# A change to a kernel

A Trainium2 kernel in raw Bass. Each change is traced through the code before it is run; then its result is given, and at the end why.

## The inputs

From the reference program:

~~~python
D_MODEL = 1024
BATCH = 1
SEQ = 512
DEPTH = 2
DEC_BATCH = 8
DEC_SEQ = 8
PAST_LEN = 256
PAGE_SIZE = 128
N_HEADS_A = 8
HEAD_DIM_A = 64
WIDTH_A = N_HEADS_A * HEAD_DIM_A
Q_BLOCK = 128
WIDTH_B = 512
N_BLOCKS_B = 8
BLOCK_B = WIDTH_B // N_BLOCKS_B
CONV_B = 4
LRU_C = 8.0
WIDTH_C = 512
CONV_C = 3
N_BRANCH = 3
FFN_HIDDEN = 2816
RMS_EPS = 1e-6
IN_SIZES = (WIDTH_A, WIDTH_A, WIDTH_A, N_HEADS_A, WIDTH_B, WIDTH_B, WIDTH_C, WIDTH_C, WIDTH_C, N_BRANCH * D_MODEL)
N_IN = 3 * WIDTH_A + N_HEADS_A + 2 * WIDTH_B + 3 * WIDTH_C + N_BRANCH * D_MODEL
N_MIX = WIDTH_A + WIDTH_B + WIDTH_C
kernel_name = 'fox_rglru_shortconv_macaron_step'
~~~

The reference program's inputs, by name, type and shape:

~~~text
x_prompt: float32 [1, 512, 1024]
x_sample: float32 [8, 8, 1024]
cache_k: float32 [20, 2, 128, 8, 64]
cache_v: float32 [20, 2, 128, 8, 64]
cache_logf: float32 [20, 2, 128, 8]
state_lru_h: float32 [8, 2, 512]
state_lru_conv: float32 [8, 2, 3, 512]
state_sc_conv: float32 [8, 2, 2, 512]
page_table: int32 [8, 2]
ffn1_norm: float32 [2, 1024]
ffn1_w_in: float32 [2, 1024, 5632]
ffn1_w_out: float32 [2, 2816, 1024]
mix_norm: float32 [2, 1024]
w_in: float32 [2, 1024, 7176]
b_forget: float32 [2, 8]
q_norm: float32 [2, 64]
k_norm: float32 [2, 64]
lru_conv_w: float32 [2, 4, 512]
lru_conv_b: float32 [2, 512]
lru_wa: float32 [2, 8, 64, 64]
lru_ba: float32 [2, 512]
lru_wx: float32 [2, 8, 64, 64]
lru_bx: float32 [2, 512]
lru_lambda: float32 [2, 512]
sc_conv_w: float32 [2, 3, 512]
w_branch: float32 [2, 1536, 1024]
w_out: float32 [2, 1024, 1024]
ffn2_norm: float32 [2, 1024]
ffn2_w_in: float32 [2, 1024, 5632]
ffn2_w_out: float32 [2, 2816, 1024]
~~~

## The kernel

This version passes the check below. Parts that the changes do not touch are left out, as marked.

~~~python
from contextlib import ExitStack
import concourse.bass as bass
import numpy as np
from concourse import mybir
F32 = mybir.dt.float32
F32R = mybir.dt.float32r
BF16 = mybir.dt.bfloat16
I32 = mybir.dt.int32
ALU = mybir.AluOpType
ACT = mybir.ActivationFunctionType
AX = mybir.AxisListType
P = 128
D = 1024
KD = D // P
DEPTH = 2
SEQ = 512
QB = SEQ // P
SB, ST = 8, 8
NS = SB * ST
N = SEQ + NS
HF = N // 2
H, HD = 8, 64
PAIRS = H // 2
WID = 512
FFN = 2816
EPS = 1e-6
PAGE = 128
NPG = 2
PAST = NPG * PAGE
N_IN = 3 * WID + H + 2 * WID + 3 * WID + 3 * D
COL_Q, COL_K, COL_V, COL_F = 0, WID, 2 * WID, 3 * WID
COL_BX = COL_F + H
COL_BY, COL_SB, COL_SC, COL_SX, COL_G = (COL_BX + WID * n for n in range(1, 6))
CONV_B, CONV_C = 4, 3
HB_, HC_ = CONV_B - 1, CONV_C - 1
STEP_B, STEP_C = HB_ + ST, HC_ + ST
UB, UC = HB_ + SEQ + SB * STEP_B, HC_ + SEQ + SB * STEP_C
XB, XCW = UB - HB_, UC - HC_
SB0, SC0 = HB_ + SEQ, HC_ + SEQ
R_CW, R_CB, R_BA, R_BX, R_LAM, R_SW, R_H0, R_CS, R_SS, NR = 0, 4, 5, 6, 7, 8, 11, 19, 43, 59
O_HP, O_CP, O_SP, O_HS, O_CS, O_SS, NO = 0, 1, 4, 6, 14, 38, 54
C_ID, C_ONE, C_BONE, C_IND, C_MREP, C_REP, C_SEL, C_M12 = 0, 128, 256, 384, 896, 960, 1088, 1104
C_KEEP = 1106
C_MD, C_MS = C_KEEP, C_KEEP + P
NCONST = C_KEEP + 2 * P
NEG = -1e30
F_W = 2 * H
X_LOADS, IN_LOADS = 3, 21
class Stage:
    def __init__(self, plan, steps, units, tiles):
        assert steps == 1 or (units % 2 == 0 and tiles % 4 == 0)
        self.steps, self.units, self.tiles = steps, units, tiles
        self.first_unit, self.first_tile = plan["units"], plan["tiles"]
        plan["units"] += steps * units
        plan["tiles"] += steps * tiles
        self.plan = plan
    def slot(self, k):
        return (self.first_tile + k) % 4
    def turn(self, k, layer, step=0):
        whole = self.plan["layer_tiles"] // 4
        return layer * whole + step * (self.tiles // 4) + (self.plan["before"] + self.first_tile + k) // 4
    def unit(self, k, layer, step=0):
        return layer * self.plan["layer_units"] + step * self.units + self.first_unit + k
    def unit_slot(self, k):
        return (self.first_unit + k) % 2
AHEAD = 3
PRE_TILES = 12
def make_plan():
    plan = {"units": 0, "tiles": 0, "before": PRE_TILES, "layer_tiles": 0, "layer_units": 0}
    s = {}
    def ffn(name):
        s[name + "norm"] = Stage(plan, 1, 0, 1)
        s[name] = []
        for pairs in (4, 4, 3):
            s[name].append((Stage(plan, pairs, 2, 4), Stage(plan, 2, 2, 4), 2 * pairs))
    ffn("ffn1")
    s["mixnorm"] = Stage(plan, 1, 0, 1)
    s["fv"] = Stage(plan, 1, 2, 8)
    s["pair"] = Stage(plan, PAIRS, 4, 24)
    s["state"] = Stage(plan, 1, 0, 1)
    s["merge"] = Stage(plan, 4, 6, 12)
    s["out"] = Stage(plan, 2, 2, 4)
    ffn("ffn2")
    plan["tiles_used"] = plan["tiles"]
    plan["tiles"] += -plan["tiles"] % 4
    plan["layer_tiles"], plan["layer_units"] = plan["tiles"], plan["units"]
    assert plan["units"] % 2 == 0
    return s, plan
def sequences(buf, first, step, at, n):
    return buf[:, first:first + SB * step].rearrange("p (s c) -> p s c", c=step)[:, :, at:at + n]
def one_each(buf, at):
    return buf[:, SB0:SB0 + SB * STEP_B].rearrange("p (s c) -> p s c", c=STEP_B)[:, :, at]
def build(nc, t_in, t_out):
    S, plan = make_plan()
    with ExitStack() as ctx:
        ctx.enter_context(nc.allow_non_contiguous_dma(reason="one value per partition: forget biases"))
        def sem(name):
            return ctx.enter_context(nc.semaphore(name))
        def sb(name, shape, dt=F32, where=ctx):
            return where.enter_context(nc.sbuf_tensor(name, shape, dt))
        ps = [ctx.enter_context(nc.psum_tensor(f"ps{i}", [P, 2, 512], F32)) for i in range(4)]
        x = sb("x", [P, KD, N])
        hh = sb("hh", [P, KD, N], F32R)
        hl = sb("hl", [P, KD, N], F32R)
        wraw = sb("wraw", [P, 2, KD * 256])
        whi = sb("whi", [P, 2, KD * P], F32R)
        wlo = sb("wlo", [P, 2, KD * P], F32R)
        const = sb("const", [P, C_KEEP])
        identb = sb("identb", [P, P], BF16)
        maskd = sb("maskd", [P, P], BF16)
        masks = sb("masks", [P, P], BF16)
        par_all = sb("par_all", [P, DEPTH, 4 * NR])
        gains = sb("gains", [P, DEPTH + 1, 26])
# ... lines 114 to 123 left out
        wfl = sb("wfl", [P, KD * F_W + P - F_W], F32R)
# ... lines 125 to 131 left out
            ah = sb("ah", [P, 8, N], F32R, m)
            al = sb("al", [P, 8, N], F32R, m)
# ... lines 134 to 176 left out
            ml = sb("ml", [P, KD, N], F32R, m)
        x_loaded = sem("x_loaded")
        in_loaded, pages_loaded = sem("in_loaded"), sem("pages_loaded")
        unit_loaded = [sem(f"unit_loaded{i}") for i in range(2)]
        hi_ready, lo_ready = sem("hi_ready"), sem("lo_ready")
        filled = [sem(f"filled{i}") for i in range(4)]
        freed = [sem(f"freed{i}") for i in range(4)]
# ... lines 184 to 189 left out
        wf_loaded, wf_hi, wf_ready = sem("wf_loaded"), sem("wf_hi"), sem("wf_ready")
# ... lines 191 to 203 left out
        def wait_apart(eng, what, value):
            if not isinstance(value, int):
                value = eng.snap(value)
                eng.compute_val(value)
            eng.wait_ge(pre_done, 1)
            eng.wait_ge(what, value)
        def cols(k):
            return ps[k][:, :, 0:HF]
        def chunk(buf, at):
            return buf[:, bass.ds(at, 1), :].rearrange("p a n -> p (a n)")
        def norm_gain(L, at):
            return gains[:, bass.ds(L, 1), bass.ds(at, 1)].rearrange("p l n -> p (l n)")
        def two(ap):
            return ap.rearrange("p (b n) -> p b n", b=2)
        def raw_tile(u, j, rowwise=False):
            if rowwise:
                return wraw[:, u, j * 4 * P:(j + 1) * 4 * P].rearrange("p (k c) -> p k c", c=P)
            return wraw[:, u, :].rearrange("p (k c) -> p k c", c=256)[:, :, j * P:(j + 1) * P]
        def split_tile(buf, j, rowwise=False):
            n = 4 if rowwise else KD
            return buf[:, j, 0:n * P].rearrange("p (k c) -> p k c", c=P)
        def ahead(st, k):
            k2 = k + 2
            rowwise = st is S["pair"] and k2 in (6, 7)
            return k2 // 2, k2 % 2, rowwise
        block = ctx.enter_context(nc.Block())
        @block.sync
        def _(sp):
            sp.dma_start(const[:, :], t_in["const_table"][:, 0:C_KEEP]).then_inc(x_loaded, 16)
            sp.dma_start(xin[:, 0:4, :], t_in["x_prompt"].rearrange("a (b p) d -> p (a b) d", p=P)).then_inc(x_loaded, 16)
            sp.dma_start(xin[0:NS, 4, :], t_in["x_sample"].rearrange("s t d -> (s t) d")).then_inc(x_loaded, 16)
            for n, name in enumerate(("ffn1_norm", "mix_norm", "ffn2_norm")):
                sp.dma_start(rowsg[8 * n:8 * n + 8, :, :], t_in[name].rearrange("l (k p) -> k l p", p=P)).then_inc(in_loaded, 16)
            for n, name in enumerate(("q_norm", "k_norm")):
                for e in range(2):
# ... lines 239 to 241 left out
            for name, r in (("lru_conv_b", R_CB), ("lru_ba", R_BA), ("lru_bx", R_BX), ("lru_lambda", R_LAM)):
                sp.dma_start(rows[r:r + 1, :, :], t_in[name].rearrange("(a l) n -> a l n", a=1)).then_inc(in_loaded, 16)
            sp.dma_start(rows[R_H0:R_H0 + SB, :, :], t_in["state_lru_h"]).then_inc(in_loaded, 16)
            for name, r, n in (("state_lru_conv", R_CS, HB_), ("state_sc_conv", R_SS, HC_)):
                for l in range(DEPTH):
                    sp.dma_start(rows[r:r + n * SB, l, :], t_in[name][:, l, :, :]).then_inc(in_loaded, 16)
            for e in range(2):
                sp.dma_start(bfor[H * e:H * (e + 1), :], t_in["b_forget"].rearrange("l h -> h l")).then_inc(in_loaded, 16)
            sp.dma_start(cmask[:, :], t_in["const_table"][:, C_KEEP:NCONST]).then_inc(in_loaded, 16)
            sp.dma_start(pages[:], t_in["page_table"].rearrange("s g -> (s g)").rearrange("(a n) -> a n", a=1)).then_inc(pages_loaded, 16)
            def load(st, k, L, i, *parts):
                n = st.unit(k, L, i)
                u = st.unit_slot(k)
                sp.wait_ge(lo_ready, n * 2 - 2 + AHEAD)
                at = 0
                for name, k0, kc, c0, nc_ in parts:
                    src = t_in[name].rearrange("l (k p) n -> l p k n", p=P)[bass.ds(L, 1), :, k0:k0 + kc, bass.ds(c0, nc_)]
                    width = sum(q[4] for q in parts)
                    dst = wraw[:, u, 0:KD * width].rearrange("p (k c) -> p k c", c=width)[:, 0:kc, at:at + nc_]
                    sp.dma_start(dst, src.rearrange("l p k n -> p (l k) n")).then_inc(unit_loaded[u], 32 // len(parts))
                    at += nc_
            def ffn(name, L):
                w1, w2 = name + "_w_in", name + "_w_out"
                done = 0
                for st_in, st_out, kc in S[name]:
                    with sp.Fori(0, st_in.steps) as i:
                        load(st_in, 0, L, i, (w1, 0, KD, i * 256 + done * P, 256))
                        load(st_in, 1, L, i, (w1, 0, KD, i * 256 + (done * P + FFN), 256))
                    with sp.Fori(0, 2) as i:
                        for k in range(2):
                            load(st_out, k, L, i, (w2, done, kc, i * 512 + 256 * k, 256))
                    if name == "ffn1" and done == 0:
                        past_forgets(L)
                    done += kc
            def past_forgets(L):
                norm = S["ffn1norm"]
                wait_apart(sp, filled[norm.slot(0)], norm.turn(0, L) + 1)
                sp.wait_ge(pages_loaded, 16)
                for s in range(SB):
                    for g in range(NPG):
                        page = sp.value_load(pages[0:1, s * NPG + g:s * NPG + g + 1], min_val=0, max_val=t_in["cache_k"].shape[0] - 1)
                        src = t_in["cache_logf"][bass.ds(page, 1), bass.ds(L, 1), :, :].rearrange("a b t h -> (a b t) h")
                        sp.dma_start(lfp[:, g, s * H:(s + 1) * H], src).then_inc(lfp_loaded, 16)
            with sp.Fori(0, DEPTH) as L:
                sp.wait_ge(wf_ready, L + 1)
                for e in range(2):
                    src = t_in["w_in"].rearrange("l (k p) n -> l p k n", p=P)[bass.ds(L, 1), :, :, COL_F:COL_F + H]
                    sp.dma_start(wfr[:, :, H * e:H * (e + 1)], src.rearrange("l p k n -> p (l k) n")).then_inc(wf_loaded, 16)
                ffn("ffn1", L)
                fv = S["fv"]
                for k in range(2):
                    load(fv, k, L, 0, ("w_in", 0, KD, COL_V + 256 * k, 256))
                pr = S["pair"]
                with sp.Fori(0, PAIRS) as p:
                    def pages_of(name):
                        for s in range(SB):
                            for g in range(NPG):
                                page = sp.value_load(pages[0:1, s * NPG + g:s * NPG + g + 1], min_val=0, max_val=t_in["cache_k"].shape[0] - 1)
                                src = t_in[name].rearrange("a l t h d -> a l t (h d)")[bass.ds(page, 1), bass.ds(L, 1), :, bass.ds(p * P, P)]
                                sp.dma_start(kv[:, s * NPG + g, :], src.rearrange("a b t n -> (a b t) n")).then_inc(kv_loaded, 16)
                    load(pr, 0, L, p, ("w_in", 0, KD, p * P + COL_Q, P), ("w_in", 0, KD, p * P + COL_K, P))
                    load(pr, 1, L, p, ("w_in", 0, KD, p * P + COL_BX, P), ("w_in", 0, KD, p * P + COL_BY, P))
                    load(pr, 2, L, p, ("w_in", 0, KD, p * P + COL_SC, P), ("w_in", 0, KD, p * P + COL_SX, P))
                    wait_apart(sp, filled[pr.slot(21)], pr.turn(21, L, p) - 5)
                    for j, name in enumerate(("lru_wa", "lru_wx")):
                        for e in range(2):
                            src = t_in[name][bass.ds(L, 1), bass.ds(p * 2 + e, 1), :, :].rearrange("a b i j -> (a b i) j")
                            sp.dma_start(wab[HD * e:HD * (e + 1), j, HD * e:HD * (e + 1)], src).then_inc(wab_loaded, 16)
                    pages_of("cache_k")
                    load(pr, 3, L, p, ("w_in", 0, KD, p * P + COL_SB, P))
                    wait_apart(sp, filled[pr.slot(8)], pr.turn(8, L, p) + 1)
                    pages_of("cache_v")
                mg = S["merge"]
                with sp.Fori(0, mg.steps) as i:
                    for b in range(3):
                        load(mg, 2 * b, L, i, ("w_in", 0, KD, i * 256 + (COL_G + D * b), 256))
                        load(mg, 2 * b + 1, L, i, ("w_branch", 4 * b, 4, i * 256, 256))
                with sp.Fori(0, 2) as i:
                    for k in range(2):
                        load(S["out"], k, L, i, ("w_out", 0, KD, i * 512 + 256 * k, 256))
                ffn("ffn2", L)
            sp.wait_ge(lo_ready, 2 * DEPTH * plan["layer_units"] - 2 + AHEAD)
            src = t_in["w_out"].rearrange("l (k p) n -> l p k n", p=P)[0, :, :, 0:256]
            sp.dma_start(wraw[:, 0, :].rearrange("p (k c) -> p k c", c=256), src).then_inc(unit_loaded[0], 32)
            post = DEPTH * plan["layer_tiles"] + PRE_TILES
            for b in range(5):
                sp.wait_ge(freed[(post + b) % 4], (post + b) // 4 + 1)
# ... lines 329 to 333 left out
            sp.wait_ge(v_stored, DEPTH * 32)
            sp.wait_ge(k_stored, DEPTH * PAIRS * 32)
            sp.wait_ge(lf_stored, DEPTH * 32)
            sp.wait_ge(f_stored, DEPTH * 96)
        @block.tensor
        def _(pe):
            def wait_psum(st, k, L, i=0):
                pe.wait_ge(freed[st.slot(k)], st.turn(k, L, i))
            def wait_weights(st, w, L, i=0):
                pe.wait_ge(lo_ready, st.unit(0, L, i) * 2 + (w + 1 + AHEAD))
            def project(slot, w, chunks, rhs_hi, rhs_lo, start=True, stop=True, before=None):
                for c, k in enumerate(chunks):
                    if before is not None:
                        before(c)
                    wh, wl = whi[:, w % 2, c * P:(c + 1) * P], wlo[:, w % 2, c * P:(c + 1) * P]
                    for n, (weights, rhs) in enumerate(((wh, rhs_hi), (wh, rhs_lo), (wl, rhs_hi))):
                        for half in range(2):
                            last = pe.matmul(ps[slot][:, half, 0:HF], weights, rhs[:, k, half * HF:(half + 1) * HF],
                                             start=(start and c == 0 and n == 0), stop=(stop and c == len(chunks) - 1 and n == 2))
                return last
            def plain(st, k, w, chunks, rhs_hi, rhs_lo, L, i=0, before=None):
                wait_weights(st, w, L, i)
                wait_psum(st, k, L, i)
                project(st.slot(k), w, chunks, rhs_hi, rhs_lo, before=before).then_inc(filled[st.slot(k)], 1)
            def norm(st, n, L):
                pe.wait_ge(sq_added, L * 24 + 8 * (n + 1))
                wait_psum(st, 0, L)
                for half in range(2):
                    last = pe.matmul(ps[st.slot(0)][:, half, 0:HF], ones, tmp[6][:, half * HF:half * HF + HF],
                                     start=True, stop=True)
                last.then_inc(filled[st.slot(0)], 1)
            def ffn(name, n, L):
                def chunk_ready(c):
                    pe.wait_ge(h_ready, L * 24 + (8 * n + c + 1))
                done = 0
                for st_in, st_out, kc in S[name]:
                    if done == 0:
                        plain(st_in, 0, 0, range(KD), hh, hl, L, 0, before=chunk_ready)
                        norm(S[name + "norm"], n, L)
                        for k in range(1, 4):
                            plain(st_in, k, k, range(KD), hh, hl, L, 0)
                    with pe.Fori(1 if done == 0 else 0, st_in.steps) as i:
                        for k in range(4):
                            plain(st_in, k, k, range(KD), hh, hl, L, i)
                    done += kc
                    wait_apart(pe, a_ready, L * 44 + (22 * (n // 2) + done))
                    with pe.Fori(0, 2) as i:
                        for k in range(4):
                            plain(st_out, k, k, range(kc), ah, al, L, i)
            pe.wait_ge(x_loaded, X_LOADS * 16)
            for c in range(KD):
                if c >= 4:
# ... lines 386 to 405 left out
            with pe.Fori(0, DEPTH) as L:
# ... lines 407 to 421 left out
                def values(u):
                    wait_weights(fv, 2 * u + 1, L)
                    for b in range(5):
# ... lines 425 to 427 left out
                        out = ps[fv.slot(k_)][:, b // 2 % 2, (b % 2) * 256:(b % 2) * 256 + 256]
                        tok = slice(b * P, b * P + P) if b < 4 else slice(N - P, N)
                        for k in range(KD):
                            rh = whi[:, :, k * P:(k + 1) * P]
                            rl = wlo[:, :, k * P:(k + 1) * P]
                            pe.matmul(out, hh[:, k, tok], rh, start=(k == 0), stop=False)
                            pe.matmul(out, hl[:, k, tok], rh, start=False, stop=False)
                            last = pe.matmul(out, hh[:, k, tok], rl, start=False, stop=(k == KD - 1))
# ... lines 436 to 531 left out
                    def weighted(e):
                        k = (18, 23)[e]
                        pe.wait_ge(freed[pr.slot(k)], pr.turn(k, L, p) + 1)
                        for kb in range(QB):
                            last = pe.matmul(ps[pr.slot(21)][HD * e:HD * (e + 1), 0, kb * P:SEQ], vp[:, kb, HD * e:HD * (e + 1)],
                                             probt[:, koffs[kb]:koffs[kb] + (QB - kb) * P], start=(kb == 0), stop=(kb == QB - 1),
                                             skip_group_check=True)
                        return last
# ... lines 540 to 597 left out
        def _(act):
            def wait_tile(st, k, L, i=0):
                act.wait_ge(filled[st.slot(k)], st.turn(k, L, i) + 1)
            def split_ahead(st, w, k, L, i=0):
                wait_tile(st, k, L, i)
                u, j, rowwise = ahead(st, w)
                base = st.first_unit + u
                slot = base % 2
                act.wait_ge(unit_loaded[slot], L * (plan["layer_units"] // 2 * 32) + i * (st.units // 2 * 32) + (base // 2 + 1) * 32)
                act.activation(split_tile(whi, j, rowwise), raw_tile(slot, j, rowwise), ACT.Copy).then_inc(hi_ready, 1)
            def root(st, L):
                wait_tile(st, 0, L)
                act.activation(two(tmp[6][:, 0:N]), cols(st.slot(0)), ACT.Sqrt, bias=eps[:, 0:1]).then_inc(freed[st.slot(0)], 1)
# ... lines 611 to 622 left out
            def ffn(name, n, L):
                root(S[name + "norm"], L)
                done = 0
                for part, (st_in, st_out, kc) in enumerate(S[name]):
                    with act.Fori(0, st_in.steps) as i:
                        for k in range(4):
                            split_ahead(st_in, k, k, L, i)
                            if k < 2:
                                act.wait_ge(freed[st_in.slot(k)], st_in.turn(k, L, i) + 1)
                                act.activation(tmp[k][:, 0:N], tmp[k][:, 0:N], ACT.Silu).then_inc(silu_ready, 1)
                    if part < 2:
                        update(st_out, None, L)
                    elif n == 0:
                        update(st_out, 8, L, L, 8)
                    else:
                        update(st_out, 24, L, L + 1)
                    done += kc
# ... lines 640 to 650 left out
            act.wait_ge(filled[1], 3)
            act.activation(gains[:, 0:DEPTH, :].rearrange("p l n -> p (l n)"), ps[1][:, 0, 0:52], ACT.Copy).then_inc(freed[1], 1)
            for g in (10, 11):
                act.wait_ge(filled[g % 4], g // 4 + 1)
                act.activation(small[:, 60:61], ps[g % 4][:, 0, 0:1], ACT.Copy).then_inc(freed[g % 4], 1)
                act.drain()
            act.drain()
            def first_weights(j):
                act.wait_ge(unit_loaded[0], 32)
                act.activation(split_tile(whi, j), raw_tile(0, j), ACT.Copy).then_inc(hi_ready, 1)
            first_weights(0)
            for c in range(KD):
                act.activation(hh[:, c, :], x[:, c, :], ACT.Copy, scale=gains[:, 0, c:c + 1]).then_inc(hh_ready, 1)
            first_weights(1)
            act.wait_ge(pre_done, 2)
            act.activation(spt[1][:], spt[0][:], ACT.Exp, scale=-1.0).then_inc(consts_ready, 1)
            with act.Fori(0, DEPTH) as L:
                act.wait_ge(wf_loaded, L * 32 + 32)
                act.activation(wfh[:, 0:KD * F_W], wfr[:, :, :].rearrange("p k c -> p (k c)"), ACT.Copy).then_inc(wf_hi, 1)
                ffn("ffn1", 0, L)
                root(S["mixnorm"], L)
                fv = S["fv"]
                act.wait_ge(absz_ready, L + 1)
                act.activation(tmp[3][0:F_W, 0:N], tmp[2][0:F_W, 0:N], ACT.Exp, scale=-1.0).then_inc(expz_ready, 1)
                split_ahead(fv, 0, 2, L)
                split_ahead(fv, 1, 2, L)
                wait_tile(fv, 3, L)
                act.activation(cs[:, 0:PAST], ps[fv.slot(3)][:, 0, 0:PAST], ACT.Copy)
                act.activation(small[:, 11:15], ps[fv.slot(3)][:, 1, :].rearrange("p (b n) -> p b n", n=P)[:, :, 0], ACT.Copy)
                act.activation(small[:, 15:16], ps[fv.slot(3)][:, 0, 2 * P:2 * P + 1], ACT.Copy).then_inc(freed[fv.slot(3)], 1)
                act.drain()
                for u in range(2):
                    k = (1, 4)[u]
                    wait_tile(fv, k, L)
                    if u:
                        split_ahead(fv, 2, 5, L)
                        split_ahead(fv, 3, 5, L)
                    for b in range(5):
                        if b == 4:
# ... lines 690 to 701 left out
                    def free(k):
                        return freed[pr.slot(k)]
# ... lines 704 to 803 left out
            for b in range(5):
                g = post + b
                act.wait_ge(filled[g % 4], g // 4 + 1)
                act.activation(yout[:, b, :], ps[g % 4][:, :, :].rearrange("p b n -> p (b n)"), ACT.Copy).then_inc(freed[g % 4], 1)
        @block.vector
        def _(dve):
            def wait_tile(st, k, L, i=0):
                dve.wait_ge(filled[st.slot(k)], st.turn(k, L, i) + 1)
            def split_ahead(st, w, L, i=0):
                u, j, rowwise = ahead(st, w)
                slot = (st.first_unit + u) % 2
                dve.wait_ge(hi_ready, st.unit(0, L, i) * 2 + (w + 3))
                dve.tensor_tensor(split_tile(wlo, j, rowwise), raw_tile(slot, j, rowwise), split_tile(whi, j, rowwise).bitcast(F32),
                                  ALU.subtract).then_inc(lo_ready, 1)
            def rstd(st, L):
                dve.wait_ge(freed[st.slot(0)], st.turn(0, L) + 1)
                dve.reciprocal(tmp[6][:, 0:N], tmp[6][:, 0:N])
                return dve.drain()
# ... lines 822 to 834 left out
            def ffn(name, n, L):
                rstd(S[name + "norm"], L)
                done = 0
                for part, (st_in, st_out, kc) in enumerate(S[name]):
                    with dve.Fori(0, st_in.steps) as i:
                        for k in range(4):
                            split_ahead(st_in, k, L, i)
                            wait_tile(st_in, k, L, i)
                            pf = tmp[k if k < 2 else 2 + k]
                            dve.tensor_tensor(two(pf[:, 0:N]), two(tmp[6][:, 0:N]), cols(st_in.slot(k)), ALU.mult)\
                                .then_inc(freed[st_in.slot(k)], 1)
                            if k < 2:
                                continue
                            j = i * 2 + (k - 2)
                            dve.drain()
                            dve.wait_ge(silu_ready, L * 44 + i * 2 + (22 * (n // 2) + done + k - 1))
                            dve.tensor_tensor(pf[:, 0:N], pf[:, 0:N], tmp[k - 2][:, 0:N], ALU.mult)
                            dve.drain()
                            dve.tensor_copy(chunk(ah, j), pf[:, 0:N])
                            dve.drain()
                            dve.tensor_tensor(chunk(al, j), pf[:, 0:N], chunk(ah, j).bitcast(F32), ALU.subtract).then_inc(a_ready, 1)
                    if part == 2:
                        update(st_out, L, 0.5, *((8, L, 8) if n == 0 else (24, L + 1)))
                    else:
                        update(st_out, L, 0.5)
                    done += kc
            def log1p(t, r, s, s2, acc, between=None):
                dve.tensor_scalar(r, t, 2.0, None, ALU.add)
                dve.drain()
                dve.reciprocal(r, r)
                dve.drain()
                dve.tensor_tensor(s, t, r, ALU.mult)
                dve.drain()
                dve.tensor_tensor(s2, s, s, ALU.mult)
                dve.drain()
                dve.tensor_scalar(acc, s2, 1.0 / 17, None, ALU.mult)
                for k in range(15, 1, -2):
                    if k == 7 and between:
                        between()
                    dve.drain()
                    dve.scalar_tensor_tensor(out=acc, in0=acc, scalar=1.0 / k, in1=s2, op0=ALU.add, op1=ALU.mult)
                dve.drain()
                dve.scalar_tensor_tensor(out=acc, in0=acc, scalar=1.0, in1=s, op0=ALU.add, op1=ALU.mult)
                dve.drain()
                dve.tensor_scalar(acc, acc, 2.0, None, ALU.mult)
                dve.drain()
            dve.memset(eps[:, 0:1], EPS)
            dve.memset(eps[:, 1:2], 2e-35)
            dve.memset(gains[:, DEPTH, :], 0.0)
            dve.memset(wfh[:, KD * F_W:].bitcast(F32), 0.0)
            dve.memset(wfl[:, KD * F_W:].bitcast(F32), 0.0)
            dve.memset(wab[:, :, :], 0.0)
            dve.memset(small[:], 0.0).then_inc(pre_done, 1)
            dve.memset(wlo[:, 0, 0:1].bitcast(F32), 0.0).then_inc(lo_ready, AHEAD)
            dve.memset(wlo[:, 0, 1:2].bitcast(F32), 0.0).then_inc(wf_ready, 1)
            dve.wait_ge(x_loaded, X_LOADS * 16)
            dve.wait_ge(in_loaded, IN_LOADS * 16)
            dve.tensor_copy(identb[:], ident)
            dve.tensor_copy(maskd[:], cmask[:, 0:P])
            dve.tensor_copy(masks[:], cmask[:, P:2 * P]).then_inc(consts_ready, 1)
            def first_weights(j):
                dve.wait_ge(hi_ready, j + 1)
                dve.tensor_tensor(split_tile(wlo, j), raw_tile(0, j), split_tile(whi, j).bitcast(F32), ALU.subtract).then_inc(lo_ready, 1)
            dve.wait_ge(freed[1], 3)
            first_weights(0)
            for c in range(KD):
                dve.wait_ge(hh_ready, c + 1)
                dve.scalar_tensor_tensor(out=hl[:, c, :], in0=x[:, c, :], scalar=gains[:, 0, c:c + 1], in1=hh[:, c, :].bitcast(F32),
                                         op0=ALU.mult, op1=ALU.subtract).then_inc(h_ready, 1)
            first_weights(1)
            dve.wait_ge(freed[0], 3)
            lam = par_all[:, :, :].rearrange("p l (t r) -> p l t r", r=NR)[:, :, :, R_LAM]
            dve.scalar_tensor_tensor(out=spt[0][:], in0=lam, scalar=-1.0, in1=lam, op0=ALU.mult, op1=ALU.max).then_inc(pre_done, 1)
# ... lines 908 to 915 left out
            with dve.Fori(0, DEPTH) as L:
# ... lines 917 to 921 left out
                dve.tensor_tensor(wfl[:, 0:KD * F_W], wfr[:, :, :].rearrange("p k c -> p (k c)"), wfh[:, 0:KD * F_W].bitcast(F32),
                                  ALU.subtract).then_inc(wf_ready, 1)
                dve.drain()
                dve.tensor_scalar(gain[:, 24:25], gain[:, 24:25], HD ** -0.5, None, ALU.mult)
                ffn("ffn1", 0, L)
                rstd(S["mixnorm"], L).then_inc(rstd_ready, 1)
                fv = S["fv"]
                dve.memset(cp[:], 0.0)
                dve.memset(rhss[0:NS, PAST:PAST + NS], 0.0)
                dve.memset(rhss[NS:P, :], 1.0)
                for q in qeo:
# ... lines 933 to 936 left out
                wait_tile(fv, 0, L)
                dve.tensor_tensor(two(z), ps[fv.slot(0)][0:F_W, :, 0:HF], two(tmp[6][0:F_W, 0:N]), ALU.mult).then_inc(freed[fv.slot(0)], 1)
                dve.drain()
                dve.tensor_scalar(z, z, bf[:, 0:1], None, ALU.add)
                dve.drain()
                dve.scalar_tensor_tensor(out=az, in0=z, scalar=-1.0, in1=z, op0=ALU.mult, op1=ALU.max).then_inc(absz_ready, 1)
                dve.wait_ge(expz_ready, L + 1)
                t1, t2, t3 = tmp[1][0:F_W, 0:N], tmp[4][0:F_W, 0:N], tmp[5][0:F_W, 0:N]
                def splits():
                    split_ahead(fv, 0, L)
                    split_ahead(fv, 1, L)
                log1p(ez, t1, t2, t3, az, between=splits)
                dve.scalar_tensor_tensor(out=lf[:], in0=z, scalar=0.0, in1=az, op0=ALU.min, op1=ALU.subtract).then_inc(logf_ready, 1)
                dve.drain()
                c0, c1 = tmp[0][0:F_W, 0:SEQ], tmp[1][0:F_W, 0:SEQ]
# ... lines 952 to 963 left out
                dve.tensor_tensor(cp[64:64 + F_W, :], c1, mid, ALU.subtract)
                dve.drain()
                dve.tensor_scalar(ck[:], cp[:], const[0:96, C_M12:C_M12 + 1], const[0:96, C_M12 + 1:C_M12 + 2], ALU.mult, ALU.add)
                split_ahead(fv, 2, L)
                split_ahead(fv, 3, L)
                wait_tile(fv, 6, L)
                dve.tensor_tensor(tmp[3][:, 0:NS], ps[fv.slot(6)][:, 0, 0:NS], const[:, C_MREP:C_MREP + NS], ALU.mult)\
# ... lines 971 to 973 left out
                dve.drain()
                dve.wait_ge(freed[fv.slot(3)], fv.turn(3, L) + 1)
                dve.tensor_tensor_scan(cs[:], kpt[:, 0:PAST + ST], cs[:], 0.0, ALU.mult, ALU.add)
                dve.drain()
# ... lines 978 to 982 left out
                with dve.Fori(0, PAIRS) as p:
                    it = L * PAIRS + p
                    def free(k):
                        return freed[pr.slot(k)]
# ... lines 987 to 1085 left out
                    A, I_, R_, T_, XC_ = tmp[0], tmp[1], tmp[4], tmp[5], tmp[3]
                    dve.wait_ge(gates_ready, it + 1)
                    dve.scalar_tensor_tensor(out=T_[:, 0:XB], in0=R_[:, 0:XB], scalar=1.0, in1=T_[:, 0:XB], op0=ALU.add, op1=ALU.mult)\
                        .then_inc(root_in, 1)
                    dve.tensor_tensor(I_[:, 0:XB], I_[:, 0:XB], XC_[:, 0:XB], ALU.mult)
                    wait_tile(pr, 20, L, p)
                    sbp = ps[pr.slot(20)]
                    oc = o[:, bass.ds(p + 8, 1), :].rearrange("p a n -> p (a n)")
                    dve.tensor_tensor(oc[:, 0:HF], uc[:, 0:HF], sbp[:, 0, 0:HF], ALU.mult)
# ... lines 1095 to 1220 left out
    part = r % 32
# ... lines 1222 to 1231 left out
_OUTS = [
# ... lines 1233 to 1238 left out
def kernel(**inputs):
# ... lines 1240 to 1246 left out
    t_in = {name[3:]: nc.dram_tensor(name, a.shape, _mybir.dt.from_np(a.dtype), kind="ExternalInput").ap()
            for name, a in arrays.items()}
    t_out = {name: nc.dram_tensor(f"out_{name}", shape, _mybir.dt.float32, kind="ExternalOutput").ap()
# ... lines 1250 to 1254 left out
~~~

## The check

Each version is built for the chip and then run in the instruction-level simulator with its race detector on. The run must end, and the outputs must be finite and agree with the reference within bounds. A version can fail by a data race, a semaphore race, a deadlock, NaN or inf, wrong values, a read of memory that it has not written, or a refusal by the build. The simulator fills memory that was never written with NaN and refuses most reads of bytes that still belong to an earlier tile.

## Change 1, to the kernel above

~~~diff
--- before.py
+++ after.py
@@ -49,6 +49,7 @@
 class Stage:
     def __init__(self, plan, steps, units, tiles):
         assert steps == 1 or (units % 2 == 0 and tiles % 4 == 0)
+        assert units % 2 == 0 and plan["units"] % 2 == 0
         self.steps, self.units, self.tiles = steps, units, tiles
         self.first_unit, self.first_tile = plan["units"], plan["tiles"]
         plan["units"] += steps * units
@@ -59,10 +60,11 @@
     def turn(self, k, layer, step=0):
         whole = self.plan["layer_tiles"] // 4
         return layer * whole + step * (self.tiles // 4) + (self.plan["before"] + self.first_tile + k) // 4
-    def unit(self, k, layer, step=0):
-        return layer * self.plan["layer_units"] + step * self.units + self.first_unit + k
-    def unit_slot(self, k):
-        return (self.first_unit + k) % 2
+    def weight(self, w, layer, step=0):
+        return (layer * self.plan["layer_units"] + step * self.units) * 2 + (self.first_unit * 2 + w)
+    def ring_turn(self, w, layer, step=0):
+        return layer * (self.plan["layer_units"] // 2) + step * (self.units // 2) + (self.first_unit * 2 + w) // RING
+RING = 4
 AHEAD = 3
 PRE_TILES = 12
 def make_plan():
@@ -102,9 +104,10 @@
         x = sb("x", [P, KD, N])
         hh = sb("hh", [P, KD, N], F32R)
         hl = sb("hl", [P, KD, N], F32R)
-        wraw = sb("wraw", [P, 2, KD * 256])
-        whi = sb("whi", [P, 2, KD * P], F32R)
-        wlo = sb("wlo", [P, 2, KD * P], F32R)
+        with ExitStack() as m:
+            wraw = sb("wraw", [P, RING, KD * P], F32, m)
+        wlo = sb("wlo", [P, RING, KD * P], F32R)
+        whi = sb("whi", [P, RING, KD * P], F32R)
         const = sb("const", [P, C_KEEP])
         identb = sb("identb", [P, P], BF16)
         maskd = sb("maskd", [P, P], BF16)
@@ -177,7 +180,7 @@
             ml = sb("ml", [P, KD, N], F32R, m)
         x_loaded = sem("x_loaded")
         in_loaded, pages_loaded = sem("in_loaded"), sem("pages_loaded")
-        unit_loaded = [sem(f"unit_loaded{i}") for i in range(2)]
+        tile_loaded = [sem(f"tile_loaded{i}") for i in range(RING)]
         hi_ready, lo_ready = sem("hi_ready"), sem("lo_ready")
         filled = [sem(f"filled{i}") for i in range(4)]
         freed = [sem(f"freed{i}") for i in range(4)]
@@ -215,17 +218,13 @@
             return gains[:, bass.ds(L, 1), bass.ds(at, 1)].rearrange("p l n -> p (l n)")
         def two(ap):
             return ap.rearrange("p (b n) -> p b n", b=2)
-        def raw_tile(u, j, rowwise=False):
-            if rowwise:
-                return wraw[:, u, j * 4 * P:(j + 1) * 4 * P].rearrange("p (k c) -> p k c", c=P)
-            return wraw[:, u, :].rearrange("p (k c) -> p k c", c=256)[:, :, j * P:(j + 1) * P]
-        def split_tile(buf, j, rowwise=False):
-            n = 4 if rowwise else KD
-            return buf[:, j, 0:n * P].rearrange("p (k c) -> p k c", c=P)
-        def ahead(st, k):
-            k2 = k + 2
-            rowwise = st is S["pair"] and k2 in (6, 7)
-            return k2 // 2, k2 % 2, rowwise
+        def part(buf, slot, chunks):
+            return buf[:, slot, 0:chunks * P]
+        def ahead(st, w):
+            w2 = w + AHEAD
+            if st is S["pair"] and w2 in (6, 7) or st is S["merge"] and w2 in (3, 6, 7, 10, 11):
+                return w2 % RING, 4
+            return w2 % RING, KD
         block = ctx.enter_context(nc.Block())
         @block.sync
         def _(sp):
@@ -249,27 +248,21 @@
                 sp.dma_start(bfor[H * e:H * (e + 1), :], t_in["b_forget"].rearrange("l h -> h l")).then_inc(in_loaded, 16)
             sp.dma_start(cmask[:, :], t_in["const_table"][:, C_KEEP:NCONST]).then_inc(in_loaded, 16)
             sp.dma_start(pages[:], t_in["page_table"].rearrange("s g -> (s g)").rearrange("(a n) -> a n", a=1)).then_inc(pages_loaded, 16)
-            def load(st, k, L, i, *parts):
-                n = st.unit(k, L, i)
-                u = st.unit_slot(k)
-                sp.wait_ge(lo_ready, n * 2 - 2 + AHEAD)
-                at = 0
-                for name, k0, kc, c0, nc_ in parts:
-                    src = t_in[name].rearrange("l (k p) n -> l p k n", p=P)[bass.ds(L, 1), :, k0:k0 + kc, bass.ds(c0, nc_)]
-                    width = sum(q[4] for q in parts)
-                    dst = wraw[:, u, 0:KD * width].rearrange("p (k c) -> p k c", c=width)[:, 0:kc, at:at + nc_]
-                    sp.dma_start(dst, src.rearrange("l p k n -> p (l k) n")).then_inc(unit_loaded[u], 32 // len(parts))
-                    at += nc_
+            def load(st, w, L, i, name, k0, kc, c0):
+                sp.wait_ge(hi_ready, st.weight(w, L, i) + 1)
+                src = t_in[name].rearrange("l (k p) n -> l p k n", p=P)[bass.ds(L, 1), :, k0:k0 + kc, bass.ds(c0, P)]
+                dst = wraw[:, w % RING, 0:kc * P].rearrange("p (k c) -> p k c", c=P)
+                sp.dma_start(dst, src.rearrange("l p k n -> p (l k) n")).then_inc(tile_loaded[w % RING], 16)
             def ffn(name, L):
                 w1, w2 = name + "_w_in", name + "_w_out"
                 done = 0
                 for st_in, st_out, kc in S[name]:
                     with sp.Fori(0, st_in.steps) as i:
-                        load(st_in, 0, L, i, (w1, 0, KD, i * 256 + done * P, 256))
-                        load(st_in, 1, L, i, (w1, 0, KD, i * 256 + (done * P + FFN), 256))
+                        for w in range(4):
+                            load(st_in, w, L, i, w1, 0, KD, i * 256 + ((done + w % 2) * P + w // 2 * FFN))
                     with sp.Fori(0, 2) as i:
-                        for k in range(2):
-                            load(st_out, k, L, i, (w2, done, kc, i * 512 + 256 * k, 256))
+                        for w in range(4):
+                            load(st_out, w, L, i, w2, done - (KD - kc), KD, i * 512 + P * w)
                     if name == "ffn1" and done == 0:
                         past_forgets(L)
                     done += kc
@@ -289,8 +282,8 @@
                     sp.dma_start(wfr[:, :, H * e:H * (e + 1)], src.rearrange("l p k n -> p (l k) n")).then_inc(wf_loaded, 16)
                 ffn("ffn1", L)
                 fv = S["fv"]
-                for k in range(2):
-                    load(fv, k, L, 0, ("w_in", 0, KD, COL_V + 256 * k, 256))
+                for w in range(4):
+                    load(fv, w, L, 0, "w_in", 0, KD, COL_V + P * w)
                 pr = S["pair"]
                 with sp.Fori(0, PAIRS) as p:
                     def pages_of(name):
@@ -299,30 +292,33 @@
                                 page = sp.value_load(pages[0:1, s * NPG + g:s * NPG + g + 1], min_val=0, max_val=t_in["cache_k"].shape[0] - 1)
                                 src = t_in[name].rearrange("a l t h d -> a l t (h d)")[bass.ds(page, 1), bass.ds(L, 1), :, bass.ds(p * P, P)]
                                 sp.dma_start(kv[:, s * NPG + g, :], src.rearrange("a b t n -> (a b t) n")).then_inc(kv_loaded, 16)
-                    load(pr, 0, L, p, ("w_in", 0, KD, p * P + COL_Q, P), ("w_in", 0, KD, p * P + COL_K, P))
-                    load(pr, 1, L, p, ("w_in", 0, KD, p * P + COL_BX, P), ("w_in", 0, KD, p * P + COL_BY, P))
-                    load(pr, 2, L, p, ("w_in", 0, KD, p * P + COL_SC, P), ("w_in", 0, KD, p * P + COL_SX, P))
+                    for w, col in enumerate((COL_Q, COL_K, COL_BX, COL_BY, COL_SC, COL_SX)):
+                        load(pr, w, L, p, "w_in", 0, KD, p * P + col)
                     wait_apart(sp, filled[pr.slot(21)], pr.turn(21, L, p) - 5)
                     for j, name in enumerate(("lru_wa", "lru_wx")):
                         for e in range(2):
                             src = t_in[name][bass.ds(L, 1), bass.ds(p * 2 + e, 1), :, :].rearrange("a b i j -> (a b i) j")
                             sp.dma_start(wab[HD * e:HD * (e + 1), j, HD * e:HD * (e + 1)], src).then_inc(wab_loaded, 16)
                     pages_of("cache_k")
-                    load(pr, 3, L, p, ("w_in", 0, KD, p * P + COL_SB, P))
+                    for w in (6, 7):
+                        load(pr, w, L, p, "w_in", (w - 6) * 4, 4, p * P + COL_SB)
                     wait_apart(sp, filled[pr.slot(8)], pr.turn(8, L, p) + 1)
                     pages_of("cache_v")
                 mg = S["merge"]
                 with sp.Fori(0, mg.steps) as i:
                     for b in range(3):
-                        load(mg, 2 * b, L, i, ("w_in", 0, KD, i * 256 + (COL_G + D * b), 256))
-                        load(mg, 2 * b + 1, L, i, ("w_branch", 4 * b, 4, i * 256, 256))
+                        for w in range(2):
+                            load(mg, 4 * b + w, L, i, "w_in", 0, KD, i * 256 + (COL_G + D * b + P * w))
+                        for w in range(2):
+                            whole = b == 0 and w == 0
+                            load(mg, 4 * b + 2 + w, L, i, "w_branch", 4 * b, KD if whole else 4, i * 256 + P * w)
                 with sp.Fori(0, 2) as i:
-                    for k in range(2):
-                        load(S["out"], k, L, i, ("w_out", 0, KD, i * 512 + 256 * k, 256))
+                    for w in range(4):
+                        load(S["out"], w, L, i, "w_out", 0, KD, i * 512 + P * w)
                 ffn("ffn2", L)
-            sp.wait_ge(lo_ready, 2 * DEPTH * plan["layer_units"] - 2 + AHEAD)
-            src = t_in["w_out"].rearrange("l (k p) n -> l p k n", p=P)[0, :, :, 0:256]
-            sp.dma_start(wraw[:, 0, :].rearrange("p (k c) -> p k c", c=256), src).then_inc(unit_loaded[0], 32)
+            for w in range(AHEAD):
+                sp.wait_ge(hi_ready, 2 * DEPTH * plan["layer_units"] + w + 1)
+                sp.dma_start(wraw[:, w, :], t_in["w_out"][0, 0:P, :]).then_inc(tile_loaded[w], 16)
             post = DEPTH * plan["layer_tiles"] + PRE_TILES
             for b in range(5):
                 sp.wait_ge(freed[(post + b) % 4], (post + b) // 4 + 1)
@@ -340,21 +336,22 @@
             def wait_psum(st, k, L, i=0):
                 pe.wait_ge(freed[st.slot(k)], st.turn(k, L, i))
             def wait_weights(st, w, L, i=0):
-                pe.wait_ge(lo_ready, st.unit(0, L, i) * 2 + (w + 1 + AHEAD))
-            def project(slot, w, chunks, rhs_hi, rhs_lo, start=True, stop=True, before=None):
+                pe.wait_ge(lo_ready, st.weight(w, L, i) + 1)
+            def project(slot, w, chunks, rhs_hi, rhs_lo, start=True, stop=True, before=None, skip=0):
                 for c, k in enumerate(chunks):
                     if before is not None:
                         before(c)
-                    wh, wl = whi[:, w % 2, c * P:(c + 1) * P], wlo[:, w % 2, c * P:(c + 1) * P]
+                    at = slice((c + skip) * P, (c + skip + 1) * P)
+                    wh, wl = whi[:, w % RING, at], wlo[:, w % RING, at]
                     for n, (weights, rhs) in enumerate(((wh, rhs_hi), (wh, rhs_lo), (wl, rhs_hi))):
                         for half in range(2):
                             last = pe.matmul(ps[slot][:, half, 0:HF], weights, rhs[:, k, half * HF:(half + 1) * HF],
                                              start=(start and c == 0 and n == 0), stop=(stop and c == len(chunks) - 1 and n == 2))
                 return last
-            def plain(st, k, w, chunks, rhs_hi, rhs_lo, L, i=0, before=None):
+            def plain(st, k, w, chunks, rhs_hi, rhs_lo, L, i=0, before=None, skip=0):
                 wait_weights(st, w, L, i)
                 wait_psum(st, k, L, i)
-                project(st.slot(k), w, chunks, rhs_hi, rhs_lo, before=before).then_inc(filled[st.slot(k)], 1)
+                project(st.slot(k), w, chunks, rhs_hi, rhs_lo, before=before, skip=skip).then_inc(filled[st.slot(k)], 1)
             def norm(st, n, L):
                 pe.wait_ge(sq_added, L * 24 + 8 * (n + 1))
                 wait_psum(st, 0, L)
@@ -379,7 +376,7 @@
                     wait_apart(pe, a_ready, L * 44 + (22 * (n // 2) + done))
                     with pe.Fori(0, 2) as i:
                         for k in range(4):
-                            plain(st_out, k, k, range(kc), ah, al, L, i)
+                            plain(st_out, k, k, range(kc), ah, al, L, i, skip=KD - kc)
             pe.wait_ge(x_loaded, X_LOADS * 16)
             for c in range(KD):
                 if c >= 4:
@@ -428,8 +425,8 @@
                         out = ps[fv.slot(k_)][:, b // 2 % 2, (b % 2) * 256:(b % 2) * 256 + 256]
                         tok = slice(b * P, b * P + P) if b < 4 else slice(N - P, N)
                         for k in range(KD):
-                            rh = whi[:, :, k * P:(k + 1) * P]
-                            rl = wlo[:, :, k * P:(k + 1) * P]
+                            rh = whi[:, 2 * u:2 * u + 2, k * P:(k + 1) * P]
+                            rl = wlo[:, 2 * u:2 * u + 2, k * P:(k + 1) * P]
                             pe.matmul(out, hh[:, k, tok], rh, start=(k == 0), stop=False)
                             pe.matmul(out, hl[:, k, tok], rh, start=False, stop=False)
                             last = pe.matmul(out, hh[:, k, tok], rl, start=False, stop=(k == KD - 1))
@@ -600,11 +597,9 @@
                 act.wait_ge(filled[st.slot(k)], st.turn(k, L, i) + 1)
             def split_ahead(st, w, k, L, i=0):
                 wait_tile(st, k, L, i)
-                u, j, rowwise = ahead(st, w)
-                base = st.first_unit + u
-                slot = base % 2
-                act.wait_ge(unit_loaded[slot], L * (plan["layer_units"] // 2 * 32) + i * (st.units // 2 * 32) + (base // 2 + 1) * 32)
-                act.activation(split_tile(whi, j, rowwise), raw_tile(slot, j, rowwise), ACT.Copy).then_inc(hi_ready, 1)
+                slot, chunks = ahead(st, w)
+                act.wait_ge(tile_loaded[slot], st.ring_turn(w + AHEAD, L, i) * 16 + 16)
+                act.activation(part(whi, slot, chunks), part(wraw, slot, chunks), ACT.Copy).then_inc(hi_ready, 1)
             def root(st, L):
                 wait_tile(st, 0, L)
                 act.activation(two(tmp[6][:, 0:N]), cols(st.slot(0)), ACT.Sqrt, bias=eps[:, 0:1]).then_inc(freed[st.slot(0)], 1)
@@ -656,12 +651,13 @@
                 act.drain()
             act.drain()
             def first_weights(j):
-                act.wait_ge(unit_loaded[0], 32)
-                act.activation(split_tile(whi, j), raw_tile(0, j), ACT.Copy).then_inc(hi_ready, 1)
+                act.wait_ge(tile_loaded[j], 16)
+                act.activation(part(whi, j, KD), part(wraw, j, KD), ACT.Copy).then_inc(hi_ready, 1)
             first_weights(0)
             for c in range(KD):
                 act.activation(hh[:, c, :], x[:, c, :], ACT.Copy, scale=gains[:, 0, c:c + 1]).then_inc(hh_ready, 1)
-            first_weights(1)
+            for j in range(1, AHEAD):
+                first_weights(j)
             act.wait_ge(pre_done, 2)
             act.activation(spt[1][:], spt[0][:], ACT.Exp, scale=-1.0).then_inc(consts_ready, 1)
             with act.Fori(0, DEPTH) as L:
@@ -670,10 +666,11 @@
                 ffn("ffn1", 0, L)
                 root(S["mixnorm"], L)
                 fv = S["fv"]
+                split_ahead(fv, 0, 0, L)
                 act.wait_ge(absz_ready, L + 1)
                 act.activation(tmp[3][0:F_W, 0:N], tmp[2][0:F_W, 0:N], ACT.Exp, scale=-1.0).then_inc(expz_ready, 1)
-                split_ahead(fv, 0, 2, L)
                 split_ahead(fv, 1, 2, L)
+                split_ahead(fv, 2, 2, L)
                 wait_tile(fv, 3, L)
                 act.activation(cs[:, 0:PAST], ps[fv.slot(3)][:, 0, 0:PAST], ACT.Copy)
                 act.activation(small[:, 11:15], ps[fv.slot(3)][:, 1, :].rearrange("p (b n) -> p b n", n=P)[:, :, 0], ACT.Copy)
@@ -683,7 +680,6 @@
                     k = (1, 4)[u]
                     wait_tile(fv, k, L)
                     if u:
-                        split_ahead(fv, 2, 5, L)
                         split_ahead(fv, 3, 5, L)
                     for b in range(5):
                         if b == 4:
@@ -810,10 +806,9 @@
             def wait_tile(st, k, L, i=0):
                 dve.wait_ge(filled[st.slot(k)], st.turn(k, L, i) + 1)
             def split_ahead(st, w, L, i=0):
-                u, j, rowwise = ahead(st, w)
-                slot = (st.first_unit + u) % 2
-                dve.wait_ge(hi_ready, st.unit(0, L, i) * 2 + (w + 3))
-                dve.tensor_tensor(split_tile(wlo, j, rowwise), raw_tile(slot, j, rowwise), split_tile(whi, j, rowwise).bitcast(F32),
+                slot, chunks = ahead(st, w)
+                dve.wait_ge(hi_ready, st.weight(w + AHEAD, L, i) + 2)
+                dve.tensor_tensor(part(wlo, slot, chunks), part(wraw, slot, chunks), part(whi, slot, chunks).bitcast(F32),
                                   ALU.subtract).then_inc(lo_ready, 1)
             def rstd(st, L):
                 dve.wait_ge(freed[st.slot(0)], st.turn(0, L) + 1)
@@ -880,28 +875,27 @@
                 dve.drain()
             dve.memset(eps[:, 0:1], EPS)
             dve.memset(eps[:, 1:2], 2e-35)
-            dve.memset(gains[:, DEPTH, :], 0.0)
+            dve.memset(gains[:, DEPTH, :], 0.0).then_inc(hi_ready, 1)
             dve.memset(wfh[:, KD * F_W:].bitcast(F32), 0.0)
-            dve.memset(wfl[:, KD * F_W:].bitcast(F32), 0.0)
+            dve.memset(wfl[:, KD * F_W:].bitcast(F32), 0.0).then_inc(wf_ready, 1)
             dve.memset(wab[:, :, :], 0.0)
             dve.memset(small[:], 0.0).then_inc(pre_done, 1)
-            dve.memset(wlo[:, 0, 0:1].bitcast(F32), 0.0).then_inc(lo_ready, AHEAD)
-            dve.memset(wlo[:, 0, 1:2].bitcast(F32), 0.0).then_inc(wf_ready, 1)
             dve.wait_ge(x_loaded, X_LOADS * 16)
             dve.wait_ge(in_loaded, IN_LOADS * 16)
             dve.tensor_copy(identb[:], ident)
             dve.tensor_copy(maskd[:], cmask[:, 0:P])
             dve.tensor_copy(masks[:], cmask[:, P:2 * P]).then_inc(consts_ready, 1)
             def first_weights(j):
-                dve.wait_ge(hi_ready, j + 1)
-                dve.tensor_tensor(split_tile(wlo, j), raw_tile(0, j), split_tile(whi, j).bitcast(F32), ALU.subtract).then_inc(lo_ready, 1)
+                dve.wait_ge(hi_ready, j + 2)
+                dve.tensor_tensor(part(wlo, j, KD), part(wraw, j, KD), part(whi, j, KD).bitcast(F32), ALU.subtract).then_inc(lo_ready, 1)
             dve.wait_ge(freed[1], 3)
             first_weights(0)
             for c in range(KD):
                 dve.wait_ge(hh_ready, c + 1)
                 dve.scalar_tensor_tensor(out=hl[:, c, :], in0=x[:, c, :], scalar=gains[:, 0, c:c + 1], in1=hh[:, c, :].bitcast(F32),
                                          op0=ALU.mult, op1=ALU.subtract).then_inc(h_ready, 1)
-            first_weights(1)
+            for j in range(1, AHEAD):
+                first_weights(j)
             dve.wait_ge(freed[0], 3)
             lam = par_all[:, :, :].rearrange("p l (t r) -> p l t r", r=NR)[:, :, :, R_LAM]
             dve.scalar_tensor_tensor(out=spt[0][:], in0=lam, scalar=-1.0, in1=lam, op0=ALU.mult, op1=ALU.max).then_inc(pre_done, 1)
@@ -926,6 +920,7 @@
                 ffn("ffn1", 0, L)
                 rstd(S["mixnorm"], L).then_inc(rstd_ready, 1)
                 fv = S["fv"]
+                split_ahead(fv, 0, L)
                 dve.memset(cp[:], 0.0)
                 dve.memset(rhss[0:NS, PAST:PAST + NS], 0.0)
                 dve.memset(rhss[NS:P, :], 1.0)
@@ -943,8 +938,8 @@
                 dve.wait_ge(expz_ready, L + 1)
                 t1, t2, t3 = tmp[1][0:F_W, 0:N], tmp[4][0:F_W, 0:N], tmp[5][0:F_W, 0:N]
                 def splits():
-                    split_ahead(fv, 0, L)
                     split_ahead(fv, 1, L)
+                    split_ahead(fv, 2, L)
                 log1p(ez, t1, t2, t3, az, between=splits)
                 dve.scalar_tensor_tensor(out=lf[:], in0=z, scalar=0.0, in1=az, op0=ALU.min, op1=ALU.subtract).then_inc(logf_ready, 1)
                 dve.drain()
@@ -964,7 +959,6 @@
                 dve.tensor_tensor(cp[64:64 + F_W, :], c1, mid, ALU.subtract)
                 dve.drain()
                 dve.tensor_scalar(ck[:], cp[:], const[0:96, C_M12:C_M12 + 1], const[0:96, C_M12 + 1:C_M12 + 2], ALU.mult, ALU.add)
-                split_ahead(fv, 2, L)
                 split_ahead(fv, 3, L)
                 wait_tile(fv, 6, L)
                 dve.tensor_tensor(tmp[3][:, 0:NS], ps[fv.slot(6)][:, 0, 0:NS], const[:, C_MREP:C_MREP + NS], ALU.mult)\
~~~

### Trace

1. The hunks in order.
- `Stage`: asserts even units; `weight` and `ring_turn` replace `unit` and `unit_slot`; RING = 4.
- Buffers: `wraw` becomes [P, 4, 1024], allocated inside its own `with ExitStack() as m:`; `wlo` and `whi` become [P, 4, 1024].
- Semaphores: `tile_loaded[0..3]` replaces `unit_loaded[0..1]`.
- Helpers: `part`; `ahead` gives slot and chunk count, three tiles ahead.
- SP: `load` moves one 128-column tile, gated by `hi_ready`; the ffn, fv, pair, merge, out and tail loads follow.
- PE: `wait_weights`, `project` with `skip`, ffn out, `values` slices `2*u:2*u+2`.
- Act: `split_ahead`, `first_weights`, and fv splits at tiles 0, 2, 2, 5.
- DVE: `split_ahead`, initial increments, `first_weights`, moved fv splits.

2. Placement. `wraw` is entered into `m`, and `m` closes on the next line, so its bytes return to the allocator before `wlo = sb("wlo", [P, RING, KD * P], F32R)`. Both take 4 * 1024 * 4 = 16384 bytes per partition. The old three buffers took 16 + 8 + 8 = 32 KiB; three separate new ones would take 48 KiB, the aliased layout 32 KiB. So `wlo` slot s occupies the bytes of `wraw` slot s. The DVE subtract then works in place element by element, which is legal: output and `in0` have the same pattern. The consequence is that a load into `wraw[:, s]` destroys `wlo[:, s]`, which PE reads.

3. Ring numbering. With even `first_unit`, weight n sits in slot n % 4. Units are 2, 4, 6 or 0, all even, so the new assert holds. A pair step advances 8 weights and `ring_turn` by 2; a merge step 12 and 3. Each load adds 16 to its slot's semaphore, and Act waits for turn * 16 + 16. These agree.

4. Start counts. The `gains` memset raises `hi_ready` to 1. Load 0 waits for 1, load 1 for 2 (split 0 done), load 3 for 4. DVE's `first_weights(j)` waits `j + 2`. `lo_ready` starts at 0 and PE waits n + 1. Could the first `hi_ready` wait be met by Act instead? Act's split 0 waits on `tile_loaded[0]`, hence on that load, so only the memset can meet it. `wf_ready` keeps its initial 1 through the `wfl` memset.

5. The general gate. Load n waits `hi_ready >= n + 1`, which means hi splits 0 to n - 1 are complete. Split n - 1 is issued as `split_ahead` with w = n - 4. If its tile wait covers PE's use of weight n - 4, the old `wlo` in that slot is finished. In ffn: load 4 waits for split 3, issued with k = 0, w = 0, which waits for PE tile 0. That tile used weight 0. Middle and last trips use matching k and w, so the gate holds there.

6. Chunk counts. The ffn third part has `done` = 16, kc = 6: it loads chunks 14 to 21 of 22, and `skip` = 2 selects 16 to 21. Merge w = 2 is loaded whole on the first branch because it is split from pair w = 7 or merge w = 11 with KD chunks; chunks 0 to 7 of 12 exist. Merge w2 3, 6, 7, 10 and 11 use 4. Pair 6 and 7 use 4. No unwritten bytes are read.

7. The fv stage, with X its first weight. Values u = 0 use slots 0 and 1 (weights X, X+1); u = 1 uses slots 2 and 3. `split_ahead(fv, 0, 0, L)` produces weight X+3 in slot 3 and waits for fv tile 0. Is `whi[:, 3]` free? It held the last ffn-out weight, which an earlier stage's PE work consumed. That target itself appears safe.

8. Does this split also give the step 5 guarantee for load X+4? That load is `load(pr, 0, L, p, ...)` at p = 0, into slot 0. It waits `hi_ready >= X + 5`, which is exactly the initial 1 plus splits 0 to X+3. The last increment needed is the tile-0 split. DVE consumes tile 0 as `ps[fv.slot(0)][0:F_W, :, 0:HF]`, the forget projection, whose split weights are `wfh` and `wfl`. It does not use weights X or X+1. Values u = 0 end in tiles 1 and 2, as Act's `k = (1, 4)[u]` and the splits' waits on tile 2 indicate.

9. So once tile 0 is filled and Act has copied slot 3, SP may start the DMA into `wraw[:, 0, :]`. PE at that moment has `rl = wlo[:, 0:2, ...]` to read in `pe.matmul(out, hh[:, k, tok], rl, ...)`, for k = 0 to 7 and five token blocks. Those are the same bytes. Does another SP wait close it? Between the fv loads and pair load 0 SP has no wait except the one in `load`. Does Act's `absz_ready` wait close it? It now stands after the tile-0 split. Nothing orders the DMA with the u = 0 reads.

10. The PE call order of the forget tile and `values` is partly left out. If values(0) preceded tile 0 the gap would close, but tile numbering and the later tile-2 waits point to forget first; DVE also needs tile 0 early for its `log1p` chain. The old form waited on tile 2 for split w = 0.

11. The next loads. Load pair 1 into slot 1 waits for split X+4, issued with tile 2, after both u = 0 weights are used. Load pair 2 into slot 2 waits for split X+5, which is also issued at tile 2. Slot 2 holds `wlo` of X+2, read by values u = 1 up to tile 5. That is a second unordered overwrite of the same kind: tile 2 says nothing about u = 1. Pair 3 waits for X+6, split at tile 5, and is safe.

12. Remaining places. SP now reaches `pages_of("cache_k")` only after pair split 4, and `pages_of("cache_v")` after split 6. The pair's tile order is left out, so a stall there cannot be established. Tail loads wait for splits beyond all layers' weights, with 128 x 1024 shapes that match.

13. Ranking. The fv overwrites come in layer 0, before any pair work. DMA and PE are joined only by semaphores, and no printed semaphore separates these accesses. Corrupted values could follow, but the race detector should report the unordered write first. The forecast is a data race on the shared `wraw`/`wlo` bytes.

Verdict before the run: it fails with a data race (chance of passing: 11 in 100).

### Result

The version failed with a data race.

~~~text
RaceCondition: Single-core race (core 0)
WRITE(wraw) without proper synchronization with prior op READ(wlo) which is PE instruction #3299, but this WRITE is only synchronized with PE instructions through #3272. The current op is SDMA packets on HWDGE queue of SP (qSPDynamicHW) engines 0,1,2,3,4,5,6,7,8,9,10,11,12,13,14,15 (#115 on engine 0).
Prior Instruction I-3772 :  PE Matmult out=[dt.float32@ps3_set+256:[[1024, 128], [1, 256]]] in=[dt.float32r@wlo_set:[[4096, 128], [1024, 2], [1, 128]], dt.float32r@hh_set+128:[[4608, 128], [1, 128]]] start_tensor_calc=False stop_tensor_calc=False tile_size=(128, 128) tile_position=(0, 0) 
Current Instruction I-776 :  SP DMACopy out=[dt.float32@wraw_set:[[4096, 128], [128, 8], [1, 128]], R64[SP_bcreg0_lo:SP_bcreg0_hi]] in=[dt.float32@in_w_in_set:R[SP_tmp_774][[7176, 128], [918528, 8], [1, 128]], R64[SP_bcreg0_lo:SP_bcreg0_hi]] queue=qSPDynamicHW mode=Copy oob_is_err=True cce_op=AluOpType.bypass single_packet=False ant_dge_precooked=True  update:S[tile_loaded0]+=16
~~~

## Trying a fix

Steps 8 and 9 found it: the SP write with `tile_loaded0` is pair load 0, and PE instruction #3299, the `wlo` read, belongs to `values`, beyond the synchronized #3272. Step 11's slot 2 is the same slip. Splits 0 and 1 need tile 2; 2 and 3 need tile 5.

~~~diff
--- before.py
+++ after.py
@@ -667,9 +667,8 @@
                 root(S["mixnorm"], L)
                 fv = S["fv"]
-                split_ahead(fv, 0, 0, L)
                 act.wait_ge(absz_ready, L + 1)
                 act.activation(tmp[3][0:F_W, 0:N], tmp[2][0:F_W, 0:N], ACT.Exp, scale=-1.0).then_inc(expz_ready, 1)
+                split_ahead(fv, 0, 2, L)
                 split_ahead(fv, 1, 2, L)
-                split_ahead(fv, 2, 2, L)
                 wait_tile(fv, 3, L)
                 act.activation(cs[:, 0:PAST], ps[fv.slot(3)][:, 0, 0:PAST], ACT.Copy)
@@ -681,4 +680,5 @@
                     wait_tile(fv, k, L)
                     if u:
+                        split_ahead(fv, 2, 5, L)
                         split_ahead(fv, 3, 5, L)
                     for b in range(5):
@@ -921,5 +921,4 @@
                 rstd(S["mixnorm"], L).then_inc(rstd_ready, 1)
                 fv = S["fv"]
-                split_ahead(fv, 0, L)
                 dve.memset(cp[:], 0.0)
                 dve.memset(rhss[0:NS, PAST:PAST + NS], 0.0)
@@ -939,6 +938,6 @@
                 t1, t2, t3 = tmp[1][0:F_W, 0:N], tmp[4][0:F_W, 0:N], tmp[5][0:F_W, 0:N]
                 def splits():
+                    split_ahead(fv, 0, L)
                     split_ahead(fv, 1, L)
-                    split_ahead(fv, 2, L)
                 log1p(ez, t1, t2, t3, az, between=splits)
                 dve.scalar_tensor_tensor(out=lf[:], in0=z, scalar=0.0, in1=az, op0=ALU.min, op1=ALU.subtract).then_inc(logf_ready, 1)
@@ -960,4 +959,5 @@
                 dve.drain()
                 dve.tensor_scalar(ck[:], cp[:], const[0:96, C_M12:C_M12 + 1], const[0:96, C_M12 + 1:C_M12 + 2], ALU.mult, ALU.add)
+                split_ahead(fv, 2, L)
                 split_ahead(fv, 3, L)
                 wait_tile(fv, 6, L)
~~~

Pair loads 0 and 1 now wait behind tile 2, and loads 2 and 3 behind tile 5, so each overwritten `wlo` slot has had its last read. Act and DVE keep one order, and `values(1)` needs only split 0, available after tile 2. Counts and space stay unchanged. The remaining risk is a hidden pair-stage deadlock: the SP loads of weights 6 and 7 stand before `pages_of("cache_v")`, and the pair's PE order is left out. Chance of passing: 80 in 100.

The patched version failed with a data race.

~~~text
RaceCondition: Single-core race (core 0)
READ(kpt) without proper synchronization with prior op WRITE(kpt) which is DVE instruction #372, but this READ is only synchronized with DVE instructions through #371.
Prior Instruction I-9248 : DVE TensorScalarPtr out=[dt.float32@kpt_set:[[2048, 128], [1, 592]]] in=[dt.float32@tmp2_set+2:[[604, 128], [1, 592]], dt.float32@prow_set+10:[[59, 128], [1, 1]], dt.float32@kpt_set:[[2048, 128], [1, 592]]] op0=AluOpType.mult reverse0=False op1=AluOpType.add reverse1=False apply_transpose=False is_tensor_scalar_addr=False is_scalar_tensor_tensor=True is_tensor_tensor_scan=False negate_second_output=False 
Current Instruction I-9261 : DVE TensorTensor out=[dt.float32@o_set:R[DVE_tmp_9268][[6912, 128], [1, 288]]] in=[dt.float32@kpt_set:[[2048, 128], [1, 288]], dt.float32@ps2_set:[[1024, 128], [1, 288]]] op=AluOpType.mult 
~~~

### A second try, on top of the first

The first fault is gone; another that it hid now shows. DVE #372 writes `kpt[:, 0:592]` (592 is `XCW`), with `prow` at 10, R_SW + 2, the last tap. The reader, multiplying 288 columns of `kpt` by `ps2` into `o`, is `dve.tensor_tensor(oc[:, 0:HF], uc[:, 0:HF], sbp[:, 0, 0:HF], ALU.mult)`, so `uc` views `kpt`. No printed line between the `gates_ready` wait and this read drains DVE. Likely the order came round through `lo_ready`, PE and `filled` of tile 20: with two tiles ahead, pair weights 6 and 7 were split at w = 4 and 5. `w2 = w + AHEAD` makes that w = 3 and 4, likely before the write. A repair must complete the write before the read; a drain there does, without depending on split order, and covers later `uc` reads too.

~~~diff
--- before.py
+++ after.py
@@ -1086,4 +1086,5 @@
                     sbp = ps[pr.slot(20)]
                     oc = o[:, bass.ds(p + 8, 1), :].rearrange("p a n -> p (a n)")
+                    dve.drain()
                     dve.tensor_tensor(oc[:, 0:HF], uc[:, 0:HF], sbp[:, 0, 0:HF], ALU.mult)
                     dve.tensor_tensor(oc[:, HF:SEQ], uc[:, HF:SEQ], sbp[:, 1, 0:SEQ - HF], ALU.mult)
~~~

The drain completes every earlier DVE instruction, so #372 is finished when the read begins. It moves no semaphore count and needs no space, and it waits only for work already issued on its own engine, so it cannot form a cycle. The remaining risk lies in left-out pair or merge lines that also leaned on the older split spacing for an order on DVE or Act, since this read was the first of its kind to be reported. Chance of passing: 72 in 100.

The patched version passed the check.

The pass confirms the two patches together, not each moved line alone; no chip run was made. They cure both faults, but give up the change's early fv split 0, now also behind `absz_ready`. The drain also waits for the `T_` and `I_` writes, more than this read needs. "Likely the order came round through `lo_ready`" was a guess at left-out lines, as was the feared deadlock, which did not appear.

## Why change 1 failed

The rule for the shared slots: reused bytes need their last reader done before the DMA that overwrites them. It follows from `wraw` and `wlo` sharing an address; before the change they lay apart. A chip could be harmed: the Trainium skill's architecture page calls unsynchronised access to the same memory a real hazard.

The second rule: program order on the Vector engine does not by itself order a read after a write, so a drain or a semaphore wait must stand between. The Trainium skill's Vector engine page reports stale reads between consecutive instructions, and that one intervening instruction removed them. Here the `T_` and `I_` instructions intervene, so whether a chip would read stale `uc` values is not shown.

The trace in hindsight. Steps 8 and 9 decided the first message and hold, and step 2 supplied the shared bytes. Steps 8 and 10 rested on the partly left-out order of `values` and the forget tile; the message settles that doubt.

Step 11's second overwrite, pair load 2 into slot 2 after a tile-2 split, was not the one reported. The patched version lacks it, since split 2 now waits for tile 5; that fault was not run alone.

Step 12 is loose on the tail: its first load (w = 0) waits for the initial 1 plus the splits of the layers' own weights, and for none beyond them. Its open stall does not occur in the patched version in the simulator.

The trace missed the pair-stage read of `uc`, which the first fault hid. It checked the new split distance for slot reuse, but not for orders that other code may have drawn from the old spacing; the lines that would show such an order are left out.

To carry over. When a staging buffer is given the same bytes as a buffer that PE reads, check for each DMA that the event behind its semaphore count follows the last PE read of that slot, especially at a stage whose splits do not track the tiles that use the weights. When the split distance changes as well, check that each read after a write on one engine is still ordered by a drain or a semaphore wait, be it one that serves several reads or one that comes round through another engine.
